# A change to a kernel

A Trainium2 kernel in raw Bass. Each change is traced through the code before it is run; then its result is given, and at the end why.

## The inputs

From the reference program:

~~~python
D_MODEL = 1024
BATCH = 1
SEQ = 256
DEPTH = 2
N_A_LAYERS = DEPTH // 2
N_B_LAYERS = DEPTH - N_A_LAYERS
D_FF = 2816
CONV_WIDTH = 3
N_HEADS = 16
N_KV_GROUPS = 4
HEADS_PER_GROUP = N_HEADS // N_KV_GROUPS
HEAD_DIM = D_MODEL // N_HEADS
N_BRANCH = 3
CMP_BLOCK = 32
CMP_STRIDE = 16
CMP_HIDDEN = 2 * HEAD_DIM
SLC_BLOCK = 64
N_SELECT = 16
WINDOW = 512
Q_BLOCK = 128
N_BUCKETS = 32
MAX_EXACT = N_BUCKETS // 2
MAX_DISTANCE = 4096
EPS = 1e-6
NEG = -1e30
BIG = 1e30
QBLK = 128
NORM_EPS = 1e-6
ROPE_BASE = 10000.0
MAX_POS_OFFSET = 4096
A_HEADS = 8
A_HEAD_DIM = 64
IDX_HEADS = 4
IDX_DIM = 64
DSA_TOPK = 256
A_WIDTH = A_HEADS * A_HEAD_DIM
B_HEADS = 4
B_QK_DIM = 64
B_V_DIM = 128
RET_CHUNK = 128
B_WIDTH = B_HEADS * B_V_DIM
C_HEADS = 4
C_QK_DIM = 64
C_V_DIM = 128
C_WIDTH = C_HEADS * C_V_DIM
D_HEADS = 8
D_NOPE_DIM = 64
D_ROPE_DIM = 32
D_V_DIM = 64
D_Q_LORA = 256
D_KV_LORA = 128
D_WIDTH = D_HEADS * D_V_DIM
EVEN_MIX_WIDTH = A_WIDTH + B_WIDTH
EVEN_IN = sum(EVEN_WIDTHS)
def setup_inputs(seed=0):
    out = dict(first_inputs(seed))
    for name, value in second_inputs(seed + 1).items():
        if name != "x":
            out[name + "_2"] = value
    return out
def setup_inputs(seed=0):
    import zlib
    import numpy as np
    out = dict(_drawn_inputs(seed))
    spreads = {}
    factors = {'ffn2_norm': 3.116,
     'attn_q_norm': 7.746,
     'kv_norm': 5.181,
     'k_norm': 7.448,
     'cmp_pe_k': 4.583,
     'post_norm_2': 3.446,
     'diff_subln_2': 6.727,
     'mla_q_norm_2': 8.0,
     'mla_kv_norm_2': 8.0}
    for name, (base, spread) in spreads.items():
        noise = np.random.default_rng([zlib.crc32(name.encode()), seed]).standard_normal(out[name].shape)
        drawn = base * np.exp(spread * noise) if base else spread * noise
        out[name] = __import__('jax').numpy.asarray(drawn.astype(out[name].dtype))
    for name, factor in factors.items():
        out[name] = (out[name] * factor).astype(out[name].dtype)
    return out
~~~

## The kernel

This version passes the check below. Parts that the changes do not touch are left out, as marked.

~~~python
from contextlib import ExitStack
import numpy as np
import concourse.bass as bass
from concourse import mybir
F32 = mybir.dt.float32
F32R = mybir.dt.float32r
BF16 = mybir.dt.bfloat16
I32 = mybir.dt.int32
ALU = mybir.AluOpType
ACT = mybir.ActivationFunctionType
AX = mybir.AxisListType.X
P = 128
T = 256
D = 1024
KT = D // P
FF = 2816
FC = FF // P
# ... lines 18 to 26 left out
SQRT_D = 0.125
# ... lines 28 to 30 left out
FIRST = 0
C_ID, C_ONE, C_BLK, C_PB, C_PD, C_M, C_DEC, C_FRB, C_FRD, C_PM = (
    0, 128, 256, 384, 512, 640, 1024, 1024 + 4 * 384, 1025 + 4 * 384, 1026 + 4 * 384)
C_W = C_PM + 1
EW = 511
BW = 383
G_FFN1_0, G_FFN1_1, G_MIX_0, G_MIX_1, G_FFN2_0, G_FFN2_1, G_PRE_0, G_PRE_1, G_POST_0, G_POST_1, G_KV = range(11)
# ... lines 38 to 74 left out
class Tiles:
    def __init__(self, base, starts):
        self.base, self.starts = base, starts
    def __getitem__(self, key):
        rows, t, cols = key
        return self.base[rows, self.starts[t]:self.starts[t] + T][:, cols]
def build(nc, a, out):
    ctx = ExitStack()
    with ctx:
# ... lines 84 to 86 left out
        def S(name):
            if name not in sems:
                sems[name] = ctx.enter_context(nc.semaphore(name))
            return sems[name]
        raw_a = sb("raw_a", [P, 2, KT, T])
        raw_b = sb("raw_b", [P, 2, D])
        wah, wal = sb("wah", [P, 2, KT, T], F32R), sb("wal", [P, 2, KT, T], F32R)
# ... lines 94 to 96 left out
        cst = sb("cst", [P, C_W])
        arena = sb("arena", [P, 44, T])
        t384 = sb("t384", [P, 2, 2, 384])
        tcmp = sb("tcmp", [P, 30 * 16])
        onehot = sb("onehot", [33, 2 * EW])
        rb = sb("rb", [33, 16])
        vecs = arena[:, 11].rearrange("p (a b) -> p a b", a=2)
        par = sb("par", [P, 160])
# ... lines 105 to 114 left out
        angles, turn = (arena[:, 8], arena[:, 12]), arena[:, 9]
# ... lines 116 to 118 left out
        rt = sb("rt", [P, 512])
# ... lines 120 to 125 left out
        HN_AT = [T * t for t in range(KT - 1)] + [T * KT + 112, T * (KT - 1)]
        hnh, hnl = Tiles(hn_tiles, HN_AT), Tiles(hn_tiles, [2432 + at for at in HN_AT])
# ... lines 128 to 144 left out
        bank = [psum[:, 512 * i:512 * (i + 1)] for i in range(8)]
# ... lines 146 to 165 left out
        frow = t384[:, :, :, :].rearrange("p a b c -> p (a b c)")
# ... lines 167 to 229 left out
        def staged(eng, n, first, second, middle=lambda: None):
# ... lines 231 to 264 left out
        PARAMS = []
# ... lines 266 to 274 left out
        for half in range(2):
# ... lines 276 to 294 left out
        def _(sp):
            wa, wb = Ring("a"), Ring("b")
            def load_in(f, i, u):
                wa.wait_free(sp, i, u)
                s = wa.slot(u)
                for g in range(2):
                    sp.dma_start(raw_a[:, s, :, g * P:(g + 1) * P], ffn_in[f][:, :, g, bass.ds(i * T + u * P, P)]
                                 ).then_inc(wa.loaded[s], 16)
# ... lines 303 to 315 stand in the diff
                    with sp.Fori(lo, hi) as i:
                        for u in range(2):
                            load_out(i, u)
                            load_in(f, i, u + 2)
                for u in range(2):
                    load_out(FC // 2 - 1, u)
                wa.advance(FC, 2)
                wb.advance(FC)
            def load_conv():
                def load(i, u):
                    load_groups(i, u, 0, (0, 1))
                    sp.wait_ge(S("b_lo"), wb.n + u + 1 + 2 * i)
                    s = wb.slot(u)
                    sp.dma_start(raw_b[:, s], conv_out[:, bass.ds(i * 2 + u, 1), :].rearrange("p a c -> p (a c)")
                                 ).then_inc(wb.loaded[s], 16)
                    load_groups(i, u, 1, (2,))
                def load_groups(i, u, j, groups):
                    wa.wait_free(sp, 2 * i, 2 * u + j)
# ... lines 334 to 343 left out
            def load_a(dst, src):
                wa.wait_free(sp)
                s = wa.slot()
                sp.dma_start(dst(s), src).then_inc(wa.loaded[s], 16)
                wa.advance()
            def load_rows(w, order, between=lambda: None):
                v = kmaj(w)
                def load(c, sem):
                    sp.dma_start(row_tile(raw_b, raw_a, c), v[:, order[c], :]).then_inc(sem, 16)
                for c in range(2):
                    sp.wait_ge(S("b_lo"), wb.n + c + 1)
                    load(c, wb.loaded[c % 2])
                for c in range(2, 6):
                    sp.wait_ge(S("a_free"), wa.n + 1 + (c - 2) // 2)
                    load(c, S(f"row_loaded{c}"))
                between()
                for c in range(6, KT):
                    sp.wait_ge(S("b_lo"), wb.n + c - 3)
                    load(c, wb.loaded[c % 2])
            def rows_split(u):
                sp.wait_ge(S("b_lo"), wb.n + 2 * u + 6)
# ... lines 365 to 371 stand in the diff
                             ).then_inc(S("cmp_w_loaded"), 16)
            load_ffn_first(1)
            load_ffn(1, {3: lambda: load_cmp(0), 6: lambda: load_cmp(1)})
            def diagonals(u):
                for lo, w, off in ((0, T, 127), (T, P, 127 + P)):
                    sp.dma_start(t384[:, u % 2, :, lo:lo + w],
# ... lines 378 to 380 left out
            sp.wait_ge(S("bias_stored"), 128)
# ... lines 382 to 384 left out
            load_ffn(2)
            load_cols(q_w, Q_COLS)
            def later_diagonals():
                for u in range(2, 8):
                    sp.wait_ge(S("max_ready"), 3 * (u - 1))
# ... lines 390 to 397 left out
            sp.wait_ge(S("rot_ready"), 1)
            sp.dma_start(uq, kmaj(a["mla_w_uq_2"][0])).then_inc(S("latent_w_loaded"), 16)
            sp.dma_start(ukv, a["mla_w_ukv_2"][0]).then_inc(S("latent_w_loaded"), 16)
# ... lines 401 to 407 left out
            for j in range(4):
                half, tt = j // 2, j % 2
                c = slice(half * 512, (half + 1) * 512)
                if j == 2:
                    sp.wait_ge(S("y_third"), 1)
                else:
                    sp.wait_ge(S("y_copied"), min(j + 1, 3))
                sp.dma_start(out[0, tt * P:(tt + 1) * P, c], xn[:, tt, c]).then_inc(S("y_stored"), 16)
            sp.wait_ge(S("y_stored"), 64)
            sp.wait_ge(S("bias_stored"), 128)
        def whole(b):
            return b[:, :].rearrange("p (t c) -> p t c", t=2)
        def fm(chunk, dst, silu_=False):
# ... lines 421 to 423 left out
        def nat(chunk, col, n, dst, func=ACT.Copy):
# ... lines 425 to 468 left out
        def nsa_duos():
            duos = []
            for pair in range(8):
                g, heads = pair // 2, (2 * pair, 2 * pair + 1)
                rows = [slice(0, 64), slice(64, P)]
# ... lines 474 to 476 left out
                duos.append(dict(kind="cmp", q=q, k=[kcT[r, g * NC:(g + 1) * NC] for r in rows],
                                 bias=tcmp[:, :].rearrange("p (i n h) -> p h i n", i=2, h=16)[:, 2 * pair:2 * pair + 2],
                                 scale=SQRT_D, v=[vc[:, g * 64:(g + 1) * 64]] * 2, rows=rows, coef=gate[0],
                                 first=True, last=False, **tile))
                for br in range(2):
                    src = [kT if (g % 2) == half else kS for half in range(2)]
# ... lines 483 to 487 left out
        def even_duos():
            duos = []
            rows = [slice(0, 64), slice(64, P)]
            for pair in range(4):
                duos.append(dict(kind="full", q=[eq[r, pair] for r in rows], k=[ek[r, pair] for r in rows],
                                 bias=dmask[:, None, :].to_broadcast([P, 2, 384]), scale=SQRT_D,
                                 v=[[ev[:, t, h * 64:(h + 1) * 64] for t in range(2)] for h in (2 * pair, 2 * pair + 1)],
                                 rows=rows, coef=None, first=True, last=True, tile=pair, unit=pair, gate=eg[:, pair]))
            return duos
        def odd_duos():
            duos = []
            bias = causal[:, None, :].to_broadcast([P, 2, 384])
            rows = [slice(0, 64), slice(64, P)]
            for h in range(4):
                v = [cv[:, t, h * P:(h + 1) * P] for t in range(2)]
                duos.append(dict(kind="full", q=[cq[r, h] for r in rows], k=[ck[r, h] for r in rows], bias=bias,
                                 scale=SQRT_D, v=[v, v], rows=[slice(0, P)] * 2, coef="lambda", first=True, last=True,
                                 tile=h, unit=h, gate=None))
            for pair in range(4):
                hs = (2 * pair, 2 * pair + 1)
                duos.append(dict(kind="full", q=[q96[0:96, h] for h in hs], k=[k96[0:96, h] for h in hs], bias=bias,
                                 scale=96 ** -0.5, v=[[mv[:, t, h * 64:(h + 1) * 64] for t in range(2)] for h in hs],
                                 rows=rows, coef=None, first=True, last=True, tile=4 + pair, unit=4 + pair,
# ... lines 511 to 525 left out
        def _(pe):
            wb = Ring("b")
            n = dict(half=0, rn=0, sq=0, sqn=0, pj=0, ffn=0, hid=0, sa=0, tok=0, copy=0, res=RES, fold=0)
            mm = nc.tensor.matmul
            pe.sem_inc(wb.free, 2)
            def sum_squares(nacc, w, mat, src=None, dst=None):
                src = sqs[:, :] if src is None else src
# ... lines 533 to 535 left out
                if dst is bank[6]:
                    pe.wait_ge(S("rt_ready"), n["rn"])
# ... lines 538 to 542 left out
            def sum_residual():
                pe.wait_ge(S("rt_ready"), n["rn"])
                for j in range(4):
                    n["half"] += 1
                    pe.wait_ge(S("half_ready"), n["half"])
# ... lines 548 to 551 left out
            def sum_pairs():
                pe.wait_ge(S("rt_ready"), n["rn"])
# ... lines 554 to 567 left out
            def first_chunk(dsts, cols):
                for k in range(KT):
                    pe.wait_ge(S("gh_ready"), n["hn"] + k + 1)
                    for i, (dst, c) in enumerate(zip(dsts, cols)):
                        wh, wl = c(k)
                        mm(dst, wh, hnh[:, k, :], start=k == 0 and i == 0, stop=False)
                        mm(dst, wl, hnh[:, k, :], start=False, stop=False)
                for k in range(KT):
                    pe.wait_ge(S("hn_ready"), n["hn"] + k + 1)
                    for i, (dst, c) in enumerate(zip(dsts, cols)):
                        m = mm(dst, c(k)[0], hnl[:, k, :], start=False, stop=k == KT - 1 and i == len(dsts) - 1)
                n["hn"] += KT
                return m
            def mm3(dst, wh, wl, xh, xl, start, stop):
                mm(dst, wh, xh, start=start, stop=False)
                mm(dst, wh, xl, start=False, stop=False)
                return mm(dst, wl, xh, start=False, stop=stop)
            def add_rows(i, u, xh, xl, chunks, tiles=None, first=False):
# ... lines 586 to 588 left out
                th, tl = tiles or (wbh[:, s], wbl[:, s])
                for o in range(KT):
                    c = slice(o * P, (o + 1) * P)
                    m = mm3(acc(o), th[:, c], tl[:, c], xh, xl, first and o % 2 == 0, last and o % 2 == 1)
                    if last and o % 2:
                        m.then_inc(S("acc_ready"), 1)
                    elif o == KT - 1:
                        m.then_inc(wb.free, 1)
# ... lines 597 to 609 stand in the diff
                    pe.wait_ge(S("gs_ready"), n["ffn"] + u + 1 + 2 * i)
# ... lines 611 to 619 stand in the diff
                        for k in range(KT):
                            x = k if i is FIRST or k < KT - 1 else KT
                            m = mm3(b[:, g * T:(g + 1) * T], wah[:, s, k, c], wal[:, s, k, c],
                                    hnh[:, x, :], hnl[:, x, :], k == 0, k == KT - 1)
# ... lines 624 to 635 stand in the diff
                    pe.wait_ge(S("res_ready"), n["res"])
                    if not sums:
                        pe.wait_ge(S("gs_ready"), n["ffn"] + 3)
                staged(pe, FC, up, down, after_first)
                n["res"] += RES
                for k in ("ffn", "hid", "sa"):
                    n[k] += FC
                wb.advance(FC)
            def conv():
                def gates_in(i, u):
                    pe.wait_ge(S("conv_ready"), u + 1 + 2 * i)
                    b = 4 + 2 * (u % 2)
                    if i is FIRST and u == 0:
                        s = n["sa"] % 2
                        pe.wait_ge(S("a_lo"), n["sa"] + 1)
                        first_chunk([bank[b][:, g * T:(g + 1) * T] for g in range(2)],
                                    [weights(s, g) for g in range(2)]).then_inc(S("bc_ready"), 1)
                        sum_pairs()
                    for g, dst in enumerate((bank[b][:, 0:T], bank[b][:, T:2 * T], bank[b + 1][:, 0:T])):
                        if i is FIRST and u == 0 and g < 2:
                            continue
                        if g == 2 and u == 1:
                            pe.wait_ge(S("rt_ready"), n["rn"])
# ... lines 659 to 671 left out
                def after_first():
                    pe.wait_ge(S("res_ready"), n["res"])
# ... lines 674 to 678 left out
            def project(name, between=lambda chunk: None):
                jobs = JOBS[name]
                for idx, job in enumerate(jobs):
# ... lines 682 to 690 left out
                    if idx == 0:
                        def tiles(cols):
                            return lambda k: (cols(wah[:, s, k]), cols(wal[:, s, k]))
                        first_chunk([b[0:m_, at:at + T] for kind, at, cols, m_ in job["parts"]],
                                    [tiles(cols) for kind, at, cols, m_ in job["parts"]]).then_inc(S("pj_ready"), 1)
                        n["pj"] += 1
                        sum_pairs()
                        pe.wait_ge(S("res_ready"), n["res"])
# ... lines 699 to 716 left out
            def mix_out(name):
                pe.wait_ge(S("rt_ready"), n["rn"])
# ... lines 719 to 725 left out
            def attend(name, between=lambda st: None):
                duos = STAGES[name]
                M, d0, u0_ = len(duos), DBASE[name], UBASE[name]
                for st in range(M + LAG + 1):
# ... lines 730 to 766 left out
                    if st >= LAG + 1:
# ... lines 768 to 770 left out
                        o, v_, first, last = bank[4 + gu % 2], du["v"], du["first"], du["last"]
                        pt = [ptb[:, 2 * (g % 2) + i] for i in range(2)]
                        pe.wait_ge(S("pt_copied"), g + 1)
                        if first and gu >= 2:
                            pe.wait_ge(S("o_evac"), gu - 1)
                        rows = du["rows"]
                        if du["kind"] == "cmp":
                            for i in range(2):
                                x = mm(o[rows[i], 0:T], v_[i], pt[i][0:NC, 0:T], start=first, stop=last)
                        elif du["coef"] == "lambda":
                            mm(o[:, 0:T], v_[0][0], pt[0][:, 0:T], start=True, stop=False)
                            x = mm(o[:, P:T], v_[0][1], pt[0][:, T:384], start=False, stop=True)
                        else:
                            for i in range(2):
                                mm(o[rows[i], 0:T], v_[i][0], pt[i][:, 0:T], start=first, stop=False)
# ... lines 786 to 791 stand in the diff
            pe.wait_ge(S("x_loaded"), 32)
            for j in range(4):
                for t in range(2):
                    for tt in range(2):
# ... lines 796 to 822 stand in the diff
                if c in (3, 5):
                    sum_squares(1, 512, blk1)
            project("kv", kv_between)
            pe.wait_ge(S("cmp_w_loaded"), 32)
            for v in range(2):
                pe.wait_ge(S("blk_ready"), 8 * (v + 1))
                if v == 1:
                    pe.wait_ge(S("rt_ready"), n["rn"])
                for j in range(16):
                    x = mm(bank[7 - v][0:60, 0:P], blk[:, v, j, :], w1s[v][:, j, :], start=j == 0, stop=j == 15)
                x.then_inc(S("cmp_ready"), 1)
            def turn_compressed():
                for v in range(2):
                    pe.wait_ge(S("gelu_ready"), v + 1)
                    x = pe.transpose(bank[7 - v][:, T:T + 60], hcmpT[:, v, :], cst[0:60, C_ID:C_ID + 60])
# ... lines 838 to 858 left out
            def nsa_between(st):
                if st == 1:
                    sum_squares(1, 512, blk1)
                elif st == 3:
                    pe.wait_ge(S("rt_ready"), n["rn"])
# ... lines 864 to 877 left out
            def retention_scores(heads):
                for h in heads:
# ... lines 880 to 885 left out
                    mm(b[:, T:384], k[:, P:T], q[:, P:T], start=True, stop=True).then_inc(S("ret_s"), 1)
# ... lines 887 to 896 left out
            def even_between(c):
# ... lines 898 to 903 left out
                elif c == 4:
                    wait_scaled(pe, PJ["q"] + 4)
                    pe.wait_ge(S("rt_ready"), n["rn"])
# ... lines 907 to 916 left out
                elif c == 7:
                    wait_finished(pe, PJ["q"] + 6)
                    pe.wait_ge(S("rt_ready"), n["rn"])
# ... lines 920 to 937 left out
            def odd_between(c):
# ... lines 939 to 955 left out
                elif c == 6:
                    pe.wait_ge(S("rt_ready"), n["rn"])
# ... lines 958 to 984 left out
            for j in range(4):
                half, tt = j // 2, j % 2
                if Y_BANK[j] == 6:
                    pe.wait_ge(S("rt_ready"), n["rn"])
# ... lines 989 to 991 left out
            for half in range(2):
                for t in range(4):
                    pe.wait_ge(S("y_part"), 4 * half + t + 1)
# ... lines 995 to 1001 left out
        def _(act):
# ... lines 1003 to 1006 left out
            act.dma_start(cst[:, 0:C_BLK], a["consts"][:, 0:C_BLK]).then_inc(S("const_loaded"), 16)
            for dst, src in PARAMS[:NGAIN]:
                act.dma_start(dst, src).then_inc(S("gains_loaded"), 16)
# ... lines 1010 to 1051 left out
            def take_root(w, inv, dst=None, used=0, src=None):
                dst = rt if dst is None else dst
                src = bank[6] if src is None else src
# ... lines 1055 to 1063 left out
            def root_residual(src, wait):
                act.wait_ge(S("ss_ready"), n["rn"])
# ... lines 1066 to 1069 left out
                act.wait_ge(S("ss_ready"), n["rn"] + 1)
                act.wait_ge(S("rt_used"), n["rn"])
                act.activation(rt[:, 0:T], bank[6][:, 0:T], ACT.Sqrt, bias=eps[:, 0:1], scale=1.0 / D
                               ).then_inc(S("rt_ready"), 1)
                n["rn"] += 1
            def gained(g, t):
                act.activation(hnh[:, t, :], hres[:, t, :], ACT.Copy, scale=gains[:, g, t:t + 1]
                               ).then_inc(S("gh_ready"), 1)
# ... lines 1078 to 1081 left out
            def wait_residual(t):
                act.wait_ge(S("res_ready"), RES * n["res"] + (t + 1 if t < 2 else t // 2 + 2))
# ... lines 1084 to 1087 left out
            def deferred_norm(g):
                act.wait_ge(S("ss_ready"), n["rn"])
# ... lines 1090 to 1098 left out
            def root_pairs():
                act.wait_ge(S("ss_ready"), n["rn"] + 1)
                act.wait_ge(S("rt_used"), n["rn"])
                act.activation(rt[:, 0:T], bank[7][:, T:2 * T], ACT.Sqrt, bias=eps[:, 0:1], scale=1.0 / D
                               ).then_inc(S("rt_ready"), 1)
                n["rn"] += 1
            def ffn(g, after, sums=True, tasks={}, first=lambda: None, root_first=False):
                hi_b()
                def step(i, u, more_a=True, more_b=True, last=None):
                    gs = (n["ffn"] + u) % 2
                    act.wait_ge(S("gs_ready"), n["ffn"] + u + 3 + 2 * i)
                    act.activation(silu[:, gs, :], tmp[:, gs, 0:T], ACT.Silu).then_inc(S("silu_ready"), 1)
                    if more_a:
                        hi_a(2, T, i, u + 2)
                    if last is not None:
                        hi_first(after, last)
                    if more_b:
                        hi_b(i, u + 1)
                first()
                if sums:
                    act.wait_ge(S("gu_ready"), n["ffn"] + 1)
                    if not root_first:
                        hi_a(2, T, 0, 2)
                    root_pairs()
                    if root_first:
                        hi_a(2, T, 0, 2)
                    link(act.activation(lut[:, :], eps[:, :], ACT.Silu))
                last_tile_again(g)
                head = 2 + max(tasks, default=0) // 2 * 2
                for c in range(head):
                    step(c // 2, c % 2, more_a=c > 0 or not sums)
                    if c in tasks:
                        tasks[c]()
                with act.Fori(head // 2, FC // 2 - 1) as i:
                    for u in range(2):
                        step(i, u)
                n["sa"] += FC
                wa.advance(FC, 2)
                step(FC // 2 - 1, 0, False, True, 0)
                step(FC // 2 - 1, 1, False, False, 1)
                n["ffn"] += FC
                wb.advance(FC)
            def conv(after):
# ... lines 1142 to 1165 left out
                for half in range(2):
                    k = slice(4 * half, 4 * half + 4)
                    act.activation(wah[:, s, k, :], raw_a[:, wa.slot(), k, :], ACT.Copy
                                   ).then_inc(S(("half_hi", "a_hi")[half]), 1)
# ... lines 1170 to 1209 left out
            def attend(name, behind=lambda st: None):
                duos = STAGES[name]
                M, d0 = len(duos), DBASE[name]
                for st in range(M + LAG + 2):
# ... lines 1214 to 1231 left out
                    if st < M:
# ... lines 1233 to 1237 left out
                        else:
                            for m in range(2):
                                r, p = 2 * (g % ND) + m, probs(g)[:, m]
                                for lo, hi, i in ((0, T, 1), (T, 384, 0)):
                                    x = act.activation(p[:, lo:hi], p[:, lo:hi], ACT.Exp, scale=-1.0,
                                                       bias=nmx[:, r, i:i + 1], accum_out=sm[:, r, i:i + 1])
                        x.then_inc(S("exp_ready"), 1)
                    behind(st)
            act.wait_ge(S("eps_ready"), 1)
            load_root()
            act.wait_ge(S("par_ready"), 1)
            for t in range(KT):
# ... lines 1250 to 1281 stand in the diff
            ffn(G_FFN2_0, "kv")
            deferred_norm(G_KV)
            def pair(x, j):
                return [(x[:, 2 * j:2 * j + 2, :].rearrange("p t c -> p (t c)"), 512)]
            def kv_between(c):
# ... lines 1287 to 1300 left out
            def copy_compressed():
                act.wait_ge(S("cmp_turned"), 1)
                for v in range(2):
                    act.activation(hcmp[:, v, :], bank[7 - v][:, T:T + 60], ACT.Copy).then_inc(S("hcmp_ready"), 1)
# ... lines 1305 to 1327 left out
            def even_between(c):
# ... lines 1329 to 1332 left out
                if c in (4, 6):
                    for h in (c - 4, c - 3):
# ... lines 1335 to 1337 left out
                        act.activation(relus[h % 2], bank[h % 2][:, :].rearrange("p (t c) -> p t c", t=2), ACT.Relu,
                                       scale=1.0 / 16).then_inc(S("relu_ready"), 1)
                elif c in (7, 9):
                    for h in ((0, 1) if c == 7 else (2, 3)):
                        act.wait_ge(S("ret_o"), h + 1)
                        act.activation(bqk[:, h, :], bank[6 + h % 2][:, 0:T], ACT.Copy).then_inc(S("ret_out"), 1)
# ... lines 1344 to 1357 left out
            def odd_between(c):
# ... lines 1359 to 1369 left out
                elif c == 5:
                    for j in range(4):
                        act.wait_ge(S("q96_mm"), j + 1)
                        act.activation(q96[0:96, 2 * j:2 * j + 2, :].rearrange("p t c -> p (t c)"),
                                       bank[j][0:96, :], ACT.Copy).then_inc(S("q96_evac"), 1)
                elif c == 6:
                    act.wait_ge(S("mv_mm"), 1)
                    for tt in range(2):
                        act.activation(mv[:, tt, :], bank[6 + tt][:, :], ACT.Copy).then_inc(S("mv_evac"), 1)
                elif c == 7:
                    for j in range(4):
                        act.wait_ge(S("k96_mm"), j + 1)
                        act.activation(k96[0:64, 2 * j:2 * j + 2, :].rearrange("p t c -> p (t c)"),
                                       bank[j][0:64, :], ACT.Copy).then_inc(S("k96_evac"), 1)
# ... lines 1384 to 1395 left out
            for j in (0, 1, 3):
                half, tt = j // 2, j % 2
# ... lines 1398 to 1401 left out
        def _(v):
# ... lines 1403 to 1408 left out
            def inverse_root(w):
                v.wait_ge(S("rt_ready"), n["rn"] + 1)
# ... lines 1411 to 1413 left out
            def inverse_rms(tokens=False):
                v.wait_ge(S("rt_ready"), n["rn"] + 1)
# ... lines 1416 to 1420 left out
            def lo_a(w=T, i=0, u=0):
                v.wait_ge(S("a_hi"), n["sa"] + u + 1 + 2 * i)
                s = (n["sa"] + u) % 2
                v.tensor_tensor(wal[:, s, :, 0:w], raw_a[:, (n["ra"] + u) % 2, :, 0:w],
                                wah[:, s, :, 0:w].bitcast(F32), ALU.subtract).then_inc(S("a_lo"), 1)
# ... lines 1426 to 1432 left out
            def gained_lo(g, tiles=range(KT)):
                for t in tiles:
                    n["gh"] += 1
                    v.wait_ge(S("gh_ready"), n["gh"])
                    v.scalar_tensor_tensor(hnl[:, t, :], hres[:, t, :], gains[:, g, t:t + 1],
                                           hnh[:, t, :].bitcast(F32), ALU.mult, ALU.subtract
                                           ).then_inc(S("hn_ready"), 1)
# ... lines 1440 to 1476 left out
                    v.scalar_tensor_tensor(h, o, scale, h, ALU.mult, ALU.add).then_inc(S("res_ready"), 1)
# ... lines 1478 to 1508 left out
            def ffn(g, after, sums=True, tasks={}):
                if sums:
                    inverse_rms()
                n["copy"] += 1
                def step(i, u, more=True):
                    hs, gs = (n["hid"] + u) % 2, (n["ffn"] + u) % 2
                    v.wait_ge(S("gu_ready"), n["ffn"] + u + 1 + 2 * i)
                    v.tensor_tensor(tmp[:, gs, :].rearrange("p (g c) -> p g c", g=2),
                                    bank[4 + gs][:, :].rearrange("p (g c) -> p g c", g=2),
                                    rln[:, None, :].to_broadcast([P, 2, T]), ALU.mult).then_inc(S("gs_ready"), 1)
                    v.wait_ge(S("silu_ready"), n["ffn"] + u + 1 + 2 * i)
                    link(v.tensor_tensor(hf[:, hs, :], silu[:, gs, :], tmp[:, gs, T:2 * T], ALU.mult))
                    v.wait_ge(wb_free, WB["n"] + u + 1 + 2 * i)
                    split(hidh[:, hs, :], hidl[:, hs, :], hf[:, hs, :]).then_inc(S("hid_ready"), 1)
                    if more:
                        lo_a(T, i, u + 2)
                head = max(tasks, default=0) // 2 * 2 + 2
                for c in range(head):
                    step(c // 2, c % 2)
                    if c == 0:
                        v.wait_ge(S("copy_hi"), n["copy"])
                        v.scalar_tensor_tensor(hnl[:, KT, :], hres[:, KT - 1, :], gains[:, g, KT - 1:KT],
                                               hnh[:, KT, :].bitcast(F32), ALU.mult, ALU.subtract
                                               ).then_inc(S("copy_ready"), 1)
                    if c in tasks:
                        tasks[c]()
                base = link.n - 2 * head
                with v.Fori(head // 2, FC // 2 - 1) as i:
                    for u in range(2):
                        link.n = i * 4 + (base + 2 * u)
                        step(i, u)
                link.n = base + 2 * (FC - 2)
                advance_a(FC)
                step(FC // 2 - 1, 0, False)
                lo_first(after, 0)
                step(FC // 2 - 1, 1, False)
                n["ffn"] += FC
                n["hid"] += FC
                WB["n"] += FC
            wb_free = S("b_free")
            WB = dict(n=0)
            def conv(after):
                r2 = rstd[:, 0:T]
                link(v.memset(tmp[:, 0, 0:2], 0.0))
                def first_lows(half):
                    k, s = slice(4 * half, 4 * half + 4), n["sa"] % 2
                    v.wait_ge(*((S("half_hi"), 1) if half == 0 else (S("a_hi"), n["sa"] + 1)))
# ... lines 1556 to 1586 left out
                def lo_conv(i, u, j):
# ... lines 1588 to 1590 left out
                    v.tensor_tensor(wal[:, s, :, 0:w], raw_a[:, (n["ra"] + j) % 2, :, 0:w],
                                    wah[:, s, :, 0:w].bitcast(F32), ALU.subtract).then_inc(S("a_lo"), 1)
# ... lines 1593 to 1611 left out
            def attend(name, between=lambda st: None, behind=lambda st: None):
# ... lines 1613 to 1615 left out
                for st in range(M + back):
# ... lines 1617 to 1637 left out
                            link(v.scalar_tensor_tensor(p, s_, du["scale"], du["bias"], ALU.mult, ALU.add))
# ... lines 1639 to 1641 left out
                    if 1 <= st <= M:
# ... lines 1643 to 1660 left out
                        if du["coef"] == "lambda":
                            cuts = ((0, T, 1), (T, 384, 0))
# ... lines 1663 to 1675 left out
                    if st >= back and duos[st - back]["last"]:
# ... lines 1677 to 1680 left out
                        src = bank[4 + (u0_ + du["unit"]) % 2][:, 0:T]
# ... lines 1682 to 1694 left out
                        elif name != "odd" or tile >= 4:
                            v.wait_ge(S("o_evac"), u0_ + du["unit"] + 1)
                            split(hnh[:, tile, :], hnl[:, tile, :], dst).then_inc(S("tile_ready"), 1)
                        elif tile % 2:
                            v.wait_ge(S("o_evac"), u0_ + du["unit"] + 1)
                            v.sem_inc(S("c_out"), 1)
                    behind(st)
            def mix_rest(name):
                v.wait_ge(S("b_lo"), WB["n"] + 2 + POOL_LOWS[name])
                for c in range(POOL_LOWS[name], KT):
                    v.wait_ge(S("b_hi"), WB["n"] + c + 1)
# ... lines 1706 to 1711 stand in the diff
            for lo, hi in RESIDUALS:
                v.wait_ge(S("xt_ready"), lo // 2 + 1)
# ... lines 1714 to 1727 stand in the diff
            v.sem_inc(S("a_lo"), 1)
            v.sem_inc(S("a_free"), 1)
            n["sqn"] += 4
# ... lines 1731 to 1738 stand in the diff
                link(v.tensor_scalar(ang, ang, cst[:, col:col + 1], None, ALU.mult))
                link(v.tensor_scalar(turn[:, :], ang, 1.0 / (2 * np.pi), MAGIC, ALU.mult, ALU.add))
                link(v.tensor_scalar(turn[:, :], turn[:, :], -MAGIC, None, ALU.add))
                for part in (PI_A, PI_B, PI_C):
                    link(v.scalar_tensor_tensor(ang, turn[:, :], -part, ang, ALU.mult, ALU.add))
                link(v.tensor_scalar(ang, ang, float(np.float32(3.14159)), float(np.float32(-3.14159)),
                                     ALU.min, ALU.max))
                v.sem_inc(S("ang_ready"), 1)
            def cosines(i):
                v.wait_ge(S("sin_ready"), i + 1)
                c = rope[:, 2 * i, :]
                link(v.tensor_tensor(c, c, c, ALU.mult))
                link(v.tensor_scalar(c, c, -2.0, 1.0, ALU.mult, ALU.add))
# ... lines 1752 to 1759 stand in the diff
            residual(1.0, G_FFN2_0)
            lo_first("ffn", 1)
            ffn(G_FFN2_0, "kv")
            residual(0.5, G_KV)
            lo_first("kv", 1)
# ... lines 1765 to 1770 left out
            gained_lo(G_FFN1_1)
# ... lines 1772 to 1789 left out
            def late_queries(st):
                if st in (6, 9, 12, 15):
                    j, t = 2 + (st - 6) // 6, (st // 3) % 2
                    if t == 0:
                        v.wait_ge(S("rt_ready"), n["rn"] + 1)
# ... lines 1795 to 1836 left out
            def group_root(j):
                v.wait_ge(S("rt_ready"), n["rn"] + 1)
# ... lines 1839 to 1956 left out
            def c_norm(j):
                v.wait_ge(S("rt_ready"), n["rn"] + (1, 2)[j == 0])
# ... lines 1959 to 1976 left out
        def _(g):
# ... lines 1978 to 1988 left out
            def low_quarters(low, full, high):
                for q in range(4):
                    c = slice(q * T, (q + 1) * T)
# ... lines 1992 to 1997 left out
            def rows(chunks_):
                chunks(g, chunks_, lo_b)
                n["b"] += chunks_
            g.memset(rb[32:33, :], 1.0).then_inc(S("rb_one"), 1)
            g.dma_start(onehot[:, :], a["onehot"]).then_inc(S("onehot_loaded"), 16)
            g.dma_start(rb[0:32, :], a["rel_bias"]).then_inc(S("onehot_loaded"), 16)
            for dst, src in PARAMS[NGAIN:6]:
# ... lines 2005 to 2016 stand in the diff
                                frow[0:16, None, 0:BW].to_broadcast([16, 16, BW])).then_inc(S("bias_stored"), 16)
            n["b"] += FC
            fold_squares()
            after_first_a("conv")
            rows(KT)
            fold_squares()
            after_first_a("ffn")
            rows(FC)
# ... lines 2025 to 2030 left out
            g.wait_ge(S("par_ready"), 2)
            for w in range(2):
                for gr in range(4):
                    for b in range(2):
                        src = raw if gr % 2 == b else raws
# ... lines 2036 to 2081 left out
def kernel(**inputs):
# ... lines 2083 to 2085 left out
    consts, onehot = shape_constants()
# ... lines 2087 to 2095 left out
~~~

## The check

Each version is built for the chip and then run in the instruction-level simulator with its race detector on. The run must end, and the outputs must be finite and agree with the reference within bounds. A version can fail by a data race, a semaphore race, a deadlock, NaN or inf, wrong values, a read of memory that it has not written, or a refusal by the build. The simulator fills memory that was never written with NaN and refuses most reads of bytes that still belong to an earlier tile.

## Change 1, to the kernel above

~~~diff
--- before.py
+++ after.py
@@ -303,13 +303,19 @@
             def load_ffn_first(f):
                 for u in range(2):
                     load_in(f, 0, u)
-            def load_ffn(f, extra={}):
+            def load_ffn(f, extra={}, opening=None):
                 def load_out(i, u):
                     sp.wait_ge(S("b_lo"), wb.n + u + 1 + 2 * i)
                     s = wb.slot(u)
                     sp.dma_start(raw_b[:, s], ffn_out[f][:, bass.ds(i * 2 + u, 1), :].rearrange("p a c -> p (a c)")
                                  ).then_inc(wb.loaded[s], 16)
-                cuts = [0] + sorted(extra) + [FC // 2 - 1]
+                if opening is not None:
+                    load_out(0, 0)
+                    opening()
+                    load_in(f, 0, 2)
+                    load_out(0, 1)
+                    load_in(f, 0, 3)
+                cuts = [int(opening is not None)] + sorted(extra) + [FC // 2 - 1]
                 for lo, hi in zip(cuts, cuts[1:]):
                     if lo in extra:
                         extra[lo]()
@@ -365,7 +371,10 @@
             for tt in range(2):
                 sp.dma_start(xn[:, tt, :], a["x"][0, tt * P:(tt + 1) * P, :]).then_inc(S("x_loaded"), 16)
             load_ffn_first(0)
-            load_ffn(0)
+            def load_parameters():
+                for dst, src in PARAMS[6:]:
+                    sp.dma_start(dst, src).then_inc(S("params_loaded"), 16)
+            load_ffn(0, opening=load_parameters)
             load_conv()
             def load_cmp(v):
                 sp.dma_start(w1s[v], a[("cmp_w1_k", "cmp_w1_v")[v]].rearrange("(j p) c -> p j c", p=P)
@@ -597,13 +606,29 @@
             def weights(s, g):
                 c = slice(g * P, (g + 1) * P)
                 return lambda k: (wah[:, s, k, c], wal[:, s, k, c])
-            def first_weights(s, g):
-                def tiles(k):
-                    if g == 0 and k % 4 == 0:
+            def opening_chunk(b):
+                dsts, s = [b[:, g * T:(g + 1) * T] for g in range(2)], [weights(0, g) for g in range(2)]
+                for k in range(KT):
+                    pe.wait_ge(S("gh_ready"), k + 1)
+                    if k % 4 == 0:
+                        pe.wait_ge(S(("first_hi", "later_hi")[k // 4]), 1)
+                    for g in range(2):
+                        mm(dsts[g], s[g](k)[0], hnh[:, k, :], start=k == 0 and g == 0, stop=False)
+                for k in range(KT):
+                    pe.wait_ge(S("hn_ready"), k + 1)
+                    for g in range(2):
+                        mm(dsts[g], s[g](k)[0], hnl[:, k, :], start=False, stop=False)
+                for k in range(KT):
+                    if k % 4 == 0:
                         pe.wait_ge(S("first_lo"), k // 4 + 1)
-                    return weights(s, g)(k)
-                return tiles
-            def ffn(sums=True, extra=lambda: None, halves=False):
+                    for g in range(2):
+                        m = mm(dsts[g], s[g](k)[1], hnh[:, k, :], start=False, stop=k == KT - 1 and g == 1)
+                n["hn"] += KT
+                return m
+            def keep_busy(b, count, stationary, moving):
+                for _ in range(count):
+                    mm(b[:, 0:512], stationary, moving, start=True, stop=True)
+            def ffn(sums=True, extra=lambda: None, halves=False, ahead=lambda: None, behind=None):
                 def up(i, u):
                     if not (halves and i is FIRST and u == 0):
                         pe.wait_ge(S("a_lo"), n["sa"] + u + 1 + 2 * i)
@@ -611,9 +636,9 @@
                     s, at = (n["sa"] + u) % 2, 4 + (n["ffn"] + u) % 2
                     b = bank[at]
                     if i is FIRST and u == 0:
-                        first_chunk([b[:, g * T:(g + 1) * T] for g in range(2)],
-                                    [(first_weights if halves else weights)(s, g) for g in range(2)]
-                                    ).then_inc(S("gu_ready"), 1)
+                        (opening_chunk(b) if halves else
+                         first_chunk([b[:, g * T:(g + 1) * T] for g in range(2)], [weights(s, g) for g in range(2)])
+                         ).then_inc(S("gu_ready"), 1)
                         return
                     for g in range(2):
                         c = slice(g * P, (g + 1) * P)
@@ -624,12 +649,17 @@
                     m.then_inc(S("gu_ready"), 1)
                 n["copy"] += 1
                 def down(i, u):
+                    if behind and i is FIRST and u == 0:
+                        behind[0]()
                     pe.wait_ge(S("hid_ready"), n["ffn"] + u + 3 + 2 * i)
                     if i is FIRST and u == 1:
                         pe.wait_ge(S("copy_ready"), n["copy"])
                     hs = (n["hid"] + u) % 2
                     add_rows(i, u, hidh[:, hs, :], hidl[:, hs, :], FC, first=i is FIRST and u == 0)
+                    if behind and i is FIRST and u == 0:
+                        behind[1]()
                 def after_first():
+                    ahead()
                     if sums:
                         sum_pairs()
                     extra()
@@ -786,6 +816,9 @@
                             for i in range(2):
                                 x = mm(o[rows[i], P:T], v_[i][1], pt[i][:, T:384], start=False, stop=last)
                         x.then_inc(S("pv_done"), 1)
+            zeros = rt[:, :].bitcast(BF16)
+            pe.wait_ge(S("zeros_ready"), 1)
+            keep_busy(bank[4], 9, zeros[:, 0:P], zeros[:, 0:512])
             pe.wait_ge(S("const_loaded"), 16)
             pe.wait_ge(S("gains_loaded"), 16)
             pe.transpose(bank[6][:, 0:16], vecs[0:16, 0, :], cst[0:16, C_ID:C_ID + 16]).then_inc(S("par_turned"), 1)
@@ -796,27 +829,36 @@
                         x = pe.transpose(bank[j][:, t * T + tt * P:t * T + (tt + 1) * P],
                                          xn[:, tt, (2 * j + t) * P:(2 * j + t + 1) * P], ident)
                 x.then_inc(S("xt_ready"), 1)
-            pe.wait_ge(S("onehot_loaded"), 32)
-            pe.wait_ge(S("rb_one"), 1)
-            mm(bank[7][0:16, 0:EW], rb[:, :], onehot[:, 0:EW], start=True, stop=True).then_inc(S("rows_ready"), 1)
-            mm(bank[5][0:16, 0:EW], rb[:, :], onehot[:, EW:2 * EW], start=True, stop=True).then_inc(S("rows_ready"), 1)
-            pe.wait_ge(S("par_ready"), 1)
-            pe.wait_ge(S("turned_rows_copied"), 1)
-            for i in range(2):
+            keep_busy(bank[4], 13, zeros[:, 0:P], zeros[:, 0:512])
+            def rows(half):
+                if half == 0:
+                    pe.wait_ge(S("onehot_loaded"), 32)
+                    pe.wait_ge(S("rb_one"), 1)
+                mm(bank[6 + half][0:16, 0:EW], rb[:, :], onehot[:, half * EW:(half + 1) * EW], start=True, stop=True
+                   ).then_inc(S("rows_ready"), 1)
+            def compressed_biases(i):
+                if i == 0:
+                    pe.wait_ge(S("rows_copied"), 2)
                 for b in range(NC):
                     at = EW + 224 + P * i - 16 * b
                     x = pe.transpose(bank[6][:, (i * NC + b) * 16:(i * NC + b + 1) * 16], frow[0:16, at:at + P],
                                      cst[0:16, C_ID:C_ID + 16])
-            x.then_inc(S("bias_ready"), 1)
-            pe.wait_ge(S("bias_copied"), 1)
+                x.then_inc(S("bias_ready"), 1)
             def rest_of_parameters():
                 pe.wait_ge(S("params_loaded"), 16 * (NPAR - 6))
                 pe.wait_ge(S("norms_loaded"), 16 * (6 - NGAIN))
-                pe.wait_ge(S("tcmp_copied"), 1)
-                pe.transpose(bank[6][:, 0:120], vecs[0:120, 0, :], cst[0:120, C_ID:C_ID + 120])
-                pe.transpose(bank[6][:, 128:160], vecs[0:32, 1, :], cst[0:32, C_ID:C_ID + 32]
+                pe.wait_ge(S("rt_ready"), n["rn"])
+                pe.transpose(bank[7][:, 0:120], vecs[0:120, 0, :], cst[0:120, C_ID:C_ID + 120])
+                pe.transpose(bank[7][:, 128:160], vecs[0:32, 1, :], cst[0:32, C_ID:C_ID + 32]
                              ).then_inc(S("par_turned"), 1)
-            ffn(extra=rest_of_parameters, halves=True)
+            def first_rows():
+                rows(0)
+                rows(1)
+                pe.wait_ge(S("rows_copied"), 2)
+            def second_turns():
+                compressed_biases(1)
+                rest_of_parameters()
+            ffn(ahead=first_rows, halves=True, behind=(lambda: compressed_biases(0), second_turns))
             conv()
             ffn()
             def kv_between(c):
@@ -1250,32 +1292,31 @@
                 wait_residual(t)
                 gained(G_FFN1_0, t)
             wa.wait_loaded(act, 0, 0, 2)
-            for half in range(2):
-                k = slice(4 * half, 4 * half + 4)
-                x = act.activation(wah[:, 0, k, :], raw_a[:, 0, k, :], ACT.Copy)
-                x.then_inc(S("first_hi"), 1)
-            act.wait_ge(S("rows_ready"), 1)
-            act.activation(frow[0:16, 0:EW], bank[7][0:16, 0:EW], ACT.Copy, scale=1.0 / SQRT_D
-                           ).then_inc(S("bias_copied"), 1)
+            act.activation(wah[:, 0, 0:4, :], raw_a[:, 0, 0:4, :], ACT.Copy).then_inc(S("first_hi"), 1)
             for j in range(4):
                 square_residual(j)
             load_root()
             n["res"] += 1
-            act.wait_ge(S("first_hi"), 2)
+            act.wait_ge(S("first_hi"), 1)
             act.sem_inc(S("a_hi"), 1)
             hi_first("ffn", 1)
-            for dst, src in PARAMS[6:]:
-                act.dma_start(dst, src).then_inc(S("params_loaded"), 16)
             act.dma_start(cst[:, C_BLK:C_W], a["consts"][:, C_BLK:C_W]).then_inc(S("rest_loaded"), 16)
             act.dma_start(posi[:, :], a["positions_2"].to_broadcast([P, T])).then_inc(S("rest_loaded"), 16)
             def sines(i):
                 act.wait_ge(S("ang_ready"), i + 1)
                 act.activation(rope[:, 2 * i, :], angles[i], ACT.Sin, scale=0.5)
                 act.activation(rope[:, 2 * i + 1, :], angles[i], ACT.Sin).then_inc(S("sin_ready"), 1)
+            def copy_rows():
+                act.wait_ge(S("rows_ready"), 1)
+                act.activation(frow[0:16, 0:EW], bank[6][0:16, 0:EW], ACT.Copy, scale=1.0 / SQRT_D
+                               ).then_inc(S("rows_copied"), 1)
+                act.wait_ge(S("rows_ready"), 2)
+                act.activation(frow[0:16, EW:2 * EW], bank[7][0:16, 0:EW], ACT.Copy).then_inc(S("rows_copied"), 1)
             def copy_compressed_biases():
-                act.wait_ge(S("bias_ready"), 1)
-                act.activation(tcmp[:, 0:480], bank[6][:, 0:480], ACT.Copy).then_inc(S("tcmp_copied"), 1)
-            ffn(G_FFN1_0, "conv", tasks={4: lambda: sines(0), 5: lambda: sines(1)}, first=copy_compressed_biases, root_first=True)
+                act.wait_ge(S("bias_ready"), 2)
+                act.activation(tcmp[:, 0:480], bank[6][:, 0:480], ACT.Copy)
+            ffn(G_FFN1_0, "conv", tasks={1: copy_compressed_biases, 6: lambda: sines(0), 7: lambda: sines(1)},
+                first=copy_rows, root_first=True)
             deferred_norm(G_MIX_0)
             conv("ffn")
             deferred_norm(G_FFN2_0)
@@ -1706,6 +1747,7 @@
                     v.tensor_tensor(row_tile(wbl, wal, c), row_tile(raw_b, raw_a, c), row_tile(wbh, wah, c).bitcast(F32),
                                     ALU.subtract).then_inc(S("b_lo"), 1)
                 WB["n"] += KT
+            v.memset(rt[:, :], 0.0).then_inc(S("zeros_ready"), 1)
             v.memset(eps[:, :], EPS).then_inc(S("eps_ready"), 1)
             v.wait_ge(S("par_turned"), 1)
             v.tensor_copy(par[:, 0:16], bank[6][:, 0:16]).then_inc(S("par_ready"), 1)
@@ -1714,14 +1756,13 @@
                 v.tensor_copy(hres[:, lo:hi, :].rearrange("p t c -> p (t c)"),
                               bank[lo // 2][:, lo % 2 * T:lo % 2 * T + (hi - lo) * T]).then_inc(S("res_ready"), 1)
             v.wait_ge(S("par_ready"), 1)
+            v.wait_ge(S("res_ready"), 5)
+            v.wait_ge(S("a_loaded0"), 32)
+            v.tensor_copy(wah[:, 0, 4:8, :], raw_a[:, 0, 4:8, :]).then_inc(S("later_hi"), 1)
+            gained_lo(G_FFN1_0)
             for half in range(2):
-                v.wait_ge(S("res_ready"), (3, 5)[half])
-                gained_lo(G_FFN1_0, range(4 * half, 4 * half + 4))
-                if half == 0:
-                    v.wait_ge(S("rows_ready"), 2)
-                    v.tensor_copy(frow[0:16, EW:2 * EW], bank[5][0:16, 0:EW]).then_inc(S("turned_rows_copied"), 1)
                 k = slice(4 * half, 4 * half + 4)
-                v.wait_ge(S("first_hi"), half + 1)
+                v.wait_ge(S(("first_hi", "later_hi")[half]), 1)
                 v.tensor_tensor(wal[:, 0, k, :], raw_a[:, 0, k, :], wah[:, 0, k, :].bitcast(F32), ALU.subtract
                                 ).then_inc(S("first_lo"), 1)
             v.wait_ge(S("first_lo"), 2)
@@ -1731,8 +1772,8 @@
             lo_first("ffn", 1)
             def copy_parameters():
                 v.wait_ge(S("par_turned"), 2)
-                v.tensor_copy(par[:, 16:120], bank[6][:, 16:120])
-                link(v.tensor_copy(par[:, 128:160], bank[6][:, 128:160]))
+                v.tensor_copy(par[:, 16:120], bank[7][:, 16:120])
+                link(v.tensor_copy(par[:, 128:160], bank[7][:, 128:160]))
                 v.sem_inc(S("par_ready"), 1)
             def reduce_angle(ang, col):
                 link(v.tensor_copy(ang, posi[:, :]))
@@ -1752,8 +1793,9 @@
             def first_angle():
                 v.wait_ge(S("rest_loaded"), 32)
                 reduce_angle(angles[0], C_FRB)
-            ffn(G_FFN1_0, "conv", tasks={1: copy_parameters, 3: first_angle, 4: lambda: reduce_angle(angles[1], C_FRD),
-                               6: lambda: cosines(0), 7: lambda: cosines(1)})
+            ffn(G_FFN1_0, "conv", tasks={1: copy_parameters, 5: first_angle,
+                                                6: lambda: reduce_angle(angles[1], C_FRD),
+                                                8: lambda: cosines(0), 9: lambda: cosines(1)})
             residual(0.5, G_MIX_0)
             lo_first("conv", 1)
             conv("ffn")
@@ -2005,12 +2047,13 @@
                 g.dma_start(dst, src).then_inc(S("norms_loaded"), 16)
             g.wait_ge(S("rb_one"), 1)
             g.dma_start(lamp[:, :, :], a["diff_lambda_2"].to_broadcast([P, 4, 64])).then_inc(S("lamp_loaded"), 16)
+            g.wait_ge(S("first_lo"), 2)
             fold_squares()
             after_first_a("ffn")
             for c in range(FC):
                 lo_b(c // 2, c % 2)
                 if c == 1:
-                    g.wait_ge(S("bias_copied"), 1)
+                    g.wait_ge(S("rows_copied"), 1)
                 if c % 2 and c < 16:
                     q = slice(8 * (c - 1), 8 * (c + 1))
                     g.dma_start(fscr[q].rearrange("q h m -> h q m"),
~~~

### Trace

1. Hunks in order.
 - SP `load_ffn`: an `opening` peels trip 0 (raw_a, raw_b).
 - SP: PARAMS[6:] DMAs move here from ACT (`vecs`, params_loaded).
 - PE `opening_chunk`: three passes into bank 4; waits first_hi, later_hi, first_lo, gh_ready, hn_ready. `keep_busy` is added, and `ffn` gains `ahead` and `behind`.
 - PE main: 9 + 13 zero matmuls on rt into bank 4. Rows go to banks 6 and 7, compressed biases to bank 6 in two halves, parameter turns to bank 7.
 - ACT: only half of the first hi copy; `copy_rows` into frow; bias_ready ≥ 2; tasks at 1, 6, 7.
 - DVE: rt memset (zeros_ready), later_hi copy, one `gained_lo`, par from bank 7, tasks at 1, 5, 6, 8, 9.
 - GpSimd: wait on first_lo ≥ 2; rows_copied replaces bias_copied.

2. SP peel. FC = 22, so the old loop ran i = 0..9, each trip `load_out(i,0)`, `load_in(f,i,2)`, `load_out(i,1)`, `load_in(f,i,3)`. The opening issues exactly those four for i = 0, and cuts become [1, 10]. Trip 1 is the first dynamic trip and trip 9 the last; the tail `load_out(10, u)` is unchanged. Every chunk is loaded once, in the old order.

3. Does the earlier PARAMS[6:] load overwrite something still live? It now waits only for b_lo ≥ 1, where ACT previously had passed all residual waits. ACT already loads PARAMS[:NGAIN] and GpSimd loads PARAMS[NGAIN:6] at the start, beside the x loads, and the first transpose reads rows 0:16 while the later parameters occupy what the turn reads as rows up to 120 and the second half. The exact alias list is left out, but nothing printed touches tile 11 here. PE waits the full 16 * (NPAR - 6), so partial DMA counts do not matter.

4. Zero matmuls. DVE writes `rt` by `v.memset(...).then_inc(S("zeros_ready"), 1)` and PE waits for it. rt is [P,512] fp32, hence 1024 bf16 columns; 128 stationary and 512 moving columns fit, and the fp32 output fills one bank. Can ACT overwrite rt while the 13 later matmuls read it? The first rt write is in `root_pairs`, behind ss_ready from `sum_pairs`, which PE issues later. The Trainium skill's TensorE page says matmuls start and complete in program order, so that increment comes after the reads.

5. Bank 4 then holds zeros with has_written set. `opening_chunk` begins with start at k = 0, g = 0. By the Trainium skill's PSUM page that clears the bits of the whole bank over the quadrants written, so g = 1 overwrites on its first matmul. The rest accumulate. The products are hi·hnh, hi·hnl and lo·hnh, each once for 8 k and 2 g, as in `first_chunk`. No engine reads bank 4 before gu_ready.

6. Weight halves. ACT writes wah[:,0,0:4] with first_hi; DVE writes wah[:,0,4:8] with later_hi, after `a_loaded0` ≥ 32. `load_in` issues two DMAs of 16 per slot, so 32 is the full first load. Chunk 2 cannot add to that semaphore early, since raw slot 0 is freed by the DVE `a_free` increment after first_lo ≥ 2. Ring's naming is left out; `a_free`, `b_free` and `a_lo` fit the same pattern. The F32R output of a DVE copy matches shape [P,4,256] and dtype of the old ACT copy.

7. Readers of those halves. PE at k = 0 waits first_hi and at k = 4 waits later_hi. DVE's subtract for half 0 waits first_hi ≥ 1, and for half 1 later_hi ≥ 1, which also covers its own read after write. PE's third pass waits first_lo 1, then 2. ACT's lone `a_hi` increment no longer covers DVE's half. Who could be misled? Chunk 1 waits a_hi ≥ 2 and uses slot 1. ACT rewrites wah slot 0 for chunk 2 only after gu_ready ≥ 1, and PE had waited first_lo 2 before that. Closed.

8. Bank 6 reuse. The explicit PE wait on par_ready is gone. DVE reads bank 6 columns 0:16 before par_ready; ACT waits par_ready ≥ 1 before any `gained`; PE waits gh_ready before rows(0). The chain orders them. ACT copies bank 6 then bank 7, and `first_rows` waits rows_copied ≥ 2 before `sum_pairs` touches bank 7 columns T:2T.

9. Compressed biases. Each half emits 15 transposes and one bias_ready, two in all, matching ACT's wait of 2. frow offsets run from 511 (i = 0, b = 14) to 863 + 128 = 991, inside 1022. The scaled half still comes from onehot 0:EW and lands in frow 0:EW; the unscaled half matches the old DVE copy. GpSimd reads only 0:BW = 383, so rows_copied ≥ 1, the first ACT copy, is enough.

10. Bank 7 parameters. `rest_of_parameters` waits rt_ready ≥ n["rn"], evaluated after `sum_pairs`. That function's body is partly left out, though ACT's `root_pairs` waits ss_ready n + 1 and advances by one, so PE's count is 1. ACT's bank 7 read is then finished. DVE's copy waits par_turned ≥ 2. The next users of banks 6 and 7 are conv and norm sums, behind many later ACT and DVE products (a_hi, hid_ready), which follow the task 1 reads in order. So dropping tcmp_copied leaves no gap.

11. Deadlock at the start. ACT: hi_b, copy_rows, gu_ready, root, hi_a(…2). PE: opening, rows, sum, next up, down(0,0). Rows need onehot and rb_one, both sent by GpSimd before its new first_lo wait. first_lo needs DVE, ACT, raw_a and the PE transposes, which PE issues before the rows. No cycle.

12. Deadlock at task 1. ACT waits bias_ready 2 after step 1, having issued silu 1, hi_a chunk 3 and hi_b chunk 2. DVE waits par_turned 2 after hid chunk 1 and lo_a chunk 3. PE's `down(0,0)` needs hid chunk 0 and b weights 0, already issued. GpSimd at c = 1 waits for rows_copied, besides the b_hi in `lo_b`, which ACT's step 0 supplies. `staged` is left out, but even with chunks 2 and 3 going up first their a_lo is supplied before the tasks. No cycle.

13. Angles. ACT head = 8, loop 4..9; DVE head = 10, loop 5..9; each totals 22 chunks with the tail. ACT sines(0) follows step 6, which needs gs of chunk 6, made after DVE's task 5. sines(1) follows step 7, after DVE task 6. cosines(0) at 8 and cosines(1) at 9 find sin_ready 1 and 2 from ACT tasks 6 and 7. link: base = link.n - 20 and i*4 at i = 5 is 20, so the count continues exactly.

14. Build points. The size-changing `rt[:, :].bitcast(BF16)` is the one form with no printed twin; its result is plain bf16 matmul operands at aligned addresses. The riskiest new access is PE's write of bank 7 for parameters, closed by `pe.wait_ge(S("rt_ready"), n["rn"])`. No certain fault was met; the forecast is that the version passes, the residue being the bitcast, the Ring name and unseen aliases.

Verdict before the run: it passes the check (chance of passing: 85 in 100).

### Result

The version passed the check. It also gave the right result on a Trainium2 chip.

## Why change 1 passed

A near version failed with a data race:

~~~text
RaceCondition: Single-core race (core 0)
READ(wah) without proper synchronization with prior op WRITE(wah) which is DVE instruction #9, but this READ is only synchronized with DVE instructions through #8.
Prior Instruction I-8363 : DVE TensorCopy wait:S[a_loaded0]>=32 out=[dt.float32r@wah_set+1024:[[4096, 128], [1, 1024]]] in=[dt.float32@raw_a_set+1024:[[4096, 128], [1, 1024]]]  update:S[later_hi]++1
Current Instruction I-8382 : DVE TensorTensor out=[dt.float32r@wal_set+1024:[[4096, 128], [1, 1024]]] in=[dt.float32@raw_a_set+1024:[[4096, 128], [1, 1024]], dt.float32@wah_set+1024:[[4096, 128], [1, 1024]]] op=AluOpType.subtract  update:S[first_lo]++1
~~~

From that version to this one:

~~~diff
--- before.py
+++ after.py
@@ -650,10 +650,10 @@
                 n["copy"] += 1
                 def down(i, u):
+                    if behind and i is FIRST and u == 0:
+                        behind[0]()
                     pe.wait_ge(S("hid_ready"), n["ffn"] + u + 3 + 2 * i)
                     if i is FIRST and u == 1:
                         pe.wait_ge(S("copy_ready"), n["copy"])
                     hs = (n["hid"] + u) % 2
-                    if behind and i is FIRST and u == 0:
-                        behind[0]()
                     add_rows(i, u, hidh[:, hs, :], hidl[:, hs, :], FC, first=i is FIRST and u == 0)
                     if behind and i is FIRST and u == 0:
@@ -1761,7 +1761,7 @@
             v.tensor_copy(wah[:, 0, 4:8, :], raw_a[:, 0, 4:8, :]).then_inc(S("later_hi"), 1)
             gained_lo(G_FFN1_0)
-            v.wait_ge(S("first_hi"), 1)
             for half in range(2):
                 k = slice(4 * half, 4 * half + 4)
+                v.wait_ge(S(("first_hi", "later_hi")[half]), 1)
                 v.tensor_tensor(wal[:, 0, k, :], raw_a[:, 0, k, :], wah[:, 0, k, :].bitcast(F32), ALU.subtract
                                 ).then_inc(S("first_lo"), 1)
~~~

It could most easily break inside the DVE queue. DVE now writes `wah[:, 0, 4:8, :]` itself with `later_hi` and reads it back in the half 1 subtract. `first_hi` comes from ACT, which writes only `wah[:, 0, 0:4, :]`, so waiting on it says nothing of DVE's copy.

The near version waited only `v.wait_ge(S("first_hi"), 1)` before both halves. The message names the pair: TensorCopy I-8363, DVE instruction #9, updating `later_hi`, and TensorTensor I-8382, reading `wah_set+1024` while synchronized only through #8. Offset 1024 is tile 4 of 256 columns, hence half 1.

In this version `v.wait_ge(S(("first_hi", "later_hi")[half]), 1)` makes half 1 wait for its own producer. The deciding rule is the message's: for a read after write on DVE, program order does not count as synchronization. The Trainium skill's VectorE page agrees that the DRAIN does not make a same-engine read-after-write safe. It also says one intervening DVE op removed the staleness it measured. In the near version the eight `gained_lo` operations and the half 0 subtract stand between, so harm on a chip was unlikely there; not run.

The other hunk only moves `behind[0]()` before the `hid_ready` wait, with the same bank 6 transposes; the message does not involve it.

The trace in hindsight. The forecast was right. Step 7 decided it: half 1 waits `later_hi`, "which also covers its own read after write", exactly the pair in the near version's message. Steps 6, 10 and 12 rested partly on left-out lines: Ring's semaphore names, the body of `sum_pairs`, and `staged` with the starting credit of `hid_ready`, which `down` awaits at 3 for chunk 0. Step 4's "first rt write" passed over the left-out body of `load_root`. The pass settles these doubts, the aliases of `vecs` and the `bitcast(BF16)` for the checker; the separate chip run gave the right result.

To carry over. When part of a copy moves from ACT to the engine that later reads it, check that a wait that covers the moved copy, such as one on its own semaphore, or an explicit drain stands before the read, since DVE queue order alone is not accepted for a read after write.
